# A change to a kernel

A Trainium2 kernel in Tile for eight cores. Each change is traced through the code before it is run; then its result is given, and at the end why.

## The reference

~~~python
import jax, jax.numpy as jnp
from jax import lax
import numpy as np
D_MODEL = 2048
BATCH = 1
SEQ = 256
DEPTH = 1
N_MIXERS = 2
N_A_LAYERS = (DEPTH + N_MIXERS - 1) // N_MIXERS
N_B_LAYERS = DEPTH // N_MIXERS
HGRN_EXPAND = 128
HGRN_HEADS = D_MODEL // HGRN_EXPAND
HGRN_KEY_DIM = HGRN_HEADS * HGRN_EXPAND
HGRN_HEAD_V = D_MODEL // HGRN_HEADS
CHUNK = 64
CONV_WIDTH = 3
FFN_DIM = 5632
EPS = 1e-6
kernel_name = "bidir_hgrn2_shortconv_convffn_hybrid"
def rmsnorm(x, w):
    x32 = x.astype(jnp.float32)
    y = x32 * lax.rsqrt(jnp.mean(x32 * x32, axis=-1, keepdims=True) + EPS)
    return (y * w.astype(jnp.float32)).astype(x.dtype)
def dwconv3(z, w):
    L = z.shape[1]
    zp = jnp.pad(z, ((0, 0), (1, 1), (0, 0)))
    return w[0] * zp[:, :L] + w[1] * zp[:, 1:L + 1] + w[2] * zp[:, 2:]
def chunked_gated_recurrence(q, k, log_f, v):
    N, H, L, K = q.shape
    V = v.shape[-1]
    n_chunks = L // CHUNK
    def to_chunks(t):
        return t.reshape(N, H, n_chunks, CHUNK, t.shape[-1]).transpose(2, 0, 1, 3, 4)
    causal_in_chunk = jnp.tril(jnp.ones((CHUNK, CHUNK), dtype=bool))[:, :, None]
    def step(S, inp):
        qi, ki, gi, vi = inp
        b = jnp.cumsum(gi, axis=2)
        inter = jnp.einsum('nhtk,nhkv->nhtv', qi * jnp.exp(b), S)
        diff = b[:, :, :, None, :] - b[:, :, None, :, :]
        decay = jnp.exp(jnp.where(causal_in_chunk, diff, -jnp.inf))
        scores = jnp.einsum('nhtk,nhsk,nhtsk->nhts', qi, ki, decay)
        intra = jnp.einsum('nhts,nhsv->nhtv', scores, vi)
        b_last = b[:, :, -1]
        k_dec = ki * jnp.exp(b_last[:, :, None, :] - b)
        S_new = jnp.exp(b_last)[..., None] * S + jnp.einsum('nhck,nhcv->nhkv', k_dec, vi)
        return S_new, inter + intra
    S0 = jnp.zeros((N, H, K, V), jnp.float32)
    _, o = lax.scan(step, S0, (to_chunks(q), to_chunks(k), to_chunks(log_f), to_chunks(v)))
    return o.transpose(1, 2, 0, 3, 4).reshape(N, H, L, V)
def hgrn2_mixer(h, w_in, w_out, g_norm_w, lb_fwd, lb_bwd):
    B_, L, _ = h.shape
    K, D = HGRN_KEY_DIM, D_MODEL
    u = h @ w_in
    q, f_f, f_b, v, g = jnp.split(u, [K, 2 * K, 3 * K, 3 * K + D], axis=-1)
    q = jax.nn.silu(q)
    def gates(f_raw, lb):
        f = lb + (1.0 - lb) * jax.nn.sigmoid(f_raw.astype(jnp.float32))
        return 1.0 - f, jnp.log(f)
    k_f, lf_f = gates(f_f, lb_fwd)
    k_b, lf_b = gates(f_b, lb_bwd)
    def heads(t, d):
        return t.reshape(t.shape[0], L, HGRN_HEADS, d).transpose(0, 2, 1, 3).astype(jnp.float32)
    rev = lambda t: t[:, ::-1]
    qs = heads(jnp.concatenate([q, rev(q)], axis=0), HGRN_EXPAND)
    ks = heads(jnp.concatenate([k_f, rev(k_b)], axis=0), HGRN_EXPAND)
    ls = heads(jnp.concatenate([lf_f, rev(lf_b)], axis=0), HGRN_EXPAND)
    vs = heads(jnp.concatenate([v, rev(v)], axis=0), HGRN_HEAD_V)
    o = chunked_gated_recurrence(qs, ks, ls, vs)
    o = o[:B_] + o[B_:, :, ::-1]
    o = o.transpose(0, 2, 1, 3)
    gh = g.reshape(B_, L, HGRN_HEADS, HGRN_HEAD_V)
    o = rmsnorm(o, g_norm_w) * jax.nn.silu(gh.astype(jnp.float32))
    return o.reshape(B_, L, D).astype(h.dtype) @ w_out
def short_conv_mixer(h, w_in, w_conv, w_out):
    u = h @ w_in
    gate_b, gate_c, x_in = jnp.split(u, 3, axis=-1)
    z = dwconv3(gate_c * x_in, w_conv)
    return (gate_b * z) @ w_out
def conv_ffn(h, w_in, w_conv, w_out):
    up = dwconv3(h @ w_in, w_conv)
    gate, val = jnp.split(up, 2, axis=-1)
    return (jax.nn.silu(gate) * val) @ w_out
def setup_float32(seed: int = 0) -> dict:
    key = jax.random.key(0)
    ks = jax.random.split(key, 16)
    D, K, F = D_MODEL, HGRN_KEY_DIM, FFN_DIM
    nrm = lambda k, shape, scale: jax.random.normal(k, shape, jnp.float32) * scale
    return {
        "x": nrm(ks[0], (BATCH, SEQ, D), 1.0),
        "hgrn_w_in": nrm(ks[1], (N_A_LAYERS, D, 3 * K + 2 * D), D ** -0.5),
        "hgrn_w_out": nrm(ks[2], (N_A_LAYERS, D, D), D ** -0.5),
        "hgrn_gnorm": 1.0 + nrm(ks[3], (N_A_LAYERS, HGRN_HEAD_V), 0.02),
        "hgrn_lower_bounds": nrm(ks[4], (2, N_A_LAYERS, K), 1.0),
        "sconv_w_in": nrm(ks[5], (N_B_LAYERS, D, 3 * D), D ** -0.5),
        "sconv_w_conv": nrm(ks[6], (N_B_LAYERS, CONV_WIDTH, D), CONV_WIDTH ** -0.5),
        "sconv_w_out": nrm(ks[7], (N_B_LAYERS, D, D), D ** -0.5),
        "ffn_w_in": nrm(ks[8], (DEPTH, D, 2 * F), D ** -0.5),
        "ffn_w_conv": nrm(ks[9], (DEPTH, CONV_WIDTH, 2 * F), CONV_WIDTH ** -0.5),
        "ffn_w_out": nrm(ks[10], (DEPTH, F, D), F ** -0.5),
        "norm_pre_mix": 1.0 + nrm(ks[11], (DEPTH, D), 0.02),
        "norm_post_mix": 1.0 + nrm(ks[12], (DEPTH, D), 0.02),
        "norm_pre_ffn": 1.0 + nrm(ks[13], (DEPTH, D), 0.02),
        "norm_post_ffn": 1.0 + nrm(ks[14], (DEPTH, D), 0.02),
    }
def reference_float32(x, hgrn_w_in, hgrn_w_out, hgrn_gnorm, hgrn_lower_bounds,
              sconv_w_in, sconv_w_conv, sconv_w_out,
              ffn_w_in, ffn_w_conv, ffn_w_out,
              norm_pre_mix, norm_post_mix, norm_pre_ffn, norm_post_ffn):
    lb = jnp.cumsum(jax.nn.softmax(hgrn_lower_bounds.astype(jnp.float32), axis=1), axis=1)
    lb = lb - lb[:, :1]
    for i in range(DEPTH):
        j = i // N_MIXERS
        h = rmsnorm(x, norm_pre_mix[i])
        if i % N_MIXERS == 0:
            m = hgrn2_mixer(h, hgrn_w_in[j], hgrn_w_out[j], hgrn_gnorm[j], lb[0, j], lb[1, j])
        else:
            m = short_conv_mixer(h, sconv_w_in[j], sconv_w_conv[j], sconv_w_out[j])
        x = x + rmsnorm(m, norm_post_mix[i])
        h = rmsnorm(x, norm_pre_ffn[i])
        x = x + rmsnorm(conv_ffn(h, ffn_w_in[i], ffn_w_conv[i], ffn_w_out[i]), norm_post_ffn[i])
    return x
_drawn_inputs = setup_float32
def setup_float32(seed=0):
    import zlib
    import numpy as np
    out = dict(_drawn_inputs(seed))
    spreads = {}
    factors = {'hgrn_gnorm': 3.392, 'norm_post_mix': 3.532, 'norm_pre_ffn': 3.352, 'norm_post_ffn': 4.829}
    for name, (base, spread) in spreads.items():
        noise = np.random.default_rng([zlib.crc32(name.encode()), seed]).standard_normal(out[name].shape)
        drawn = base * np.exp(spread * noise) if base else spread * noise
        out[name] = __import__('jax').numpy.asarray(drawn.astype(out[name].dtype))
    for name, factor in factors.items():
        out[name] = (out[name] * factor).astype(out[name].dtype)
    return out
def setup_inputs():
    return {k: jnp.asarray(v).astype(jnp.bfloat16) for k, v in setup_float32(0).items()}
def reference(**inputs):
    out = reference_float32(**{k: v.astype(jnp.float32) for k, v in inputs.items()})
    return jax.tree.map(lambda v: v.astype(jnp.bfloat16), out)
~~~

## The kernel

This version passes the check below. Parts that the changes do not touch are left out, as marked.

~~~python
import dataclasses
import ml_dtypes
import numpy as np
import concourse.bass as bass
import concourse.tile as tile
from concourse import mybir
BF = mybir.dt.bfloat16
F32 = mybir.dt.float32
AF = mybir.ActivationFunctionType
ALU = mybir.AluOpType
AX = mybir.AxisListType
GROUPS = [list(range(8))]
D = 2048
SEQ = 256
FFN = 5632
FL = FFN // 8
# ... lines 17 to 31 left out
def _segment_table():
    t = np.arange(128)
    out = np.zeros((128, 9, 128), np.float32)
    def fill(slot, h, parity):
        for col in range(128):
            blk = col // h
            lo, hi = blk * h, blk * h + h
            odd = (blk % 2) if parity is None else parity
            out[(t >= lo) & (t <= col) if odd else (t > col) & (t < hi), slot, col] = 1.0
    for slot, lvl in LEVELS:
        fill(slot, 1 << lvl, None)
    fill(4, 128, 0)
    fill(8, 128, 1)
    return out.reshape(128, -1).astype(ml_dtypes.bfloat16)
def _block_masks():
    m = np.zeros((128, 5, 32), np.float32)
    full = np.zeros((128, 128), np.float32)
    for p in range(128):
        s = p % 32
        for lvl in range(5):
            h = 1 << lvl
            for t in range(32):
# ... lines 54 to 56 left out
                if t_odd != s_odd:
                    m[p, lvl, t] = 1.0
# ... lines 59 to 69 left out
def kernel(tc: tile.TileContext, ins: dict, outs: list) -> None:
# ... lines 71 to 76 left out
    x2d = ins["x"][0]
    w_in = ins["hgrn_w_in"][0]
    w_out = ins["hgrn_w_out"][0]
    f_in = ins["ffn_w_in"][0]
    f_out = ins["ffn_w_out"][0]
    f_cv = ins["ffn_w_conv"][0]
    mult, add = ALU.mult, ALU.add
    sync_edge = mybir.DependencyInfo(mybir.DependencyClass.Sync, mybir.DependencyReason.DATA)
    with (
        tc.tile_pool(name="const", bufs=1) as cst,
        tc.tile_pool(name="keep", bufs=1) as kp,
        tc.psum_pool(name="banks", bufs=1) as pp,
    ):
# ... lines 90 to 99 left out
        rowsC = cst.tile([6, FL], BF, name="rowsC")
# ... lines 101 to 118 left out
        wO1 = kp.tile([128, 16, 256], BF, name="wO1")
        wFA = kp.tile([128, 16, 2, 384], BF, name="wFA")
        wFB = kp.tile([128, 16, 2, 320], BF, name="wFB")
        wFm = kp.tile([128, 16, 2, 64], BF, name="wFm")
        wG = kp.tile([128, 8, 5, 256], BF, name="wG")
        wG2 = kp.tile([128, 4, 256], BF, name="wG2")
        malls = [kp.tile([128, 8, (T + 1) // 2 * 2], F32, name=f"mall{hf}") for hf, (_, T) in enumerate(HALVES)]
        stalls = [kp.tile([128, 8, 8], F32, name=f"stall{hf}") for hf in range(2)]
        msts = [kp.tile([128, 2, 4], F32, name=f"mst{hf}") for hf in range(2)]
        mms = [kp.tile([128, (T + 1) // 2 * 2], F32, name=f"mm{hf}") for hf, (_, T) in enumerate(HALVES)]
        sps = [kp.tile([128, 2, 4, T], BF, name=f"sp{hf}") for hf, (_, T) in enumerate(HALVES)]
        yall = [kp.tile([128, 8, SEQ], BF, name=f"yall{i}") for i in range(2)]
        def rsqrt(dst, src, scale=1.0):
            nc.scalar.activation(dst, src, AF.Ln, scale=scale, bias=epst[0 : src.shape[0], :])
            return nc.scalar.activation(dst, dst, AF.Exp, scale=-0.5)
        xv = x2d.rearrange("(g p) d -> p g d", p=128)
        wv = w_in.rearrange("(c p) (s n) -> p c s n", p=128, s=5)
        def stat_mm(pst, hf, ct, ks, first):
            t0, T = HALVES[hf]
            nj = NJ[hf]
            for j in range(2):
                lo = 0 if j == 0 else T - nj
                for k in ks:
                    nc.tensor.matmul(pst[0:nj, j, k : k + 1], sps[hf][:, ct, k, lo : lo + nj], (mean2 if k == 1 else mean1)[:], start=first and j == 0 and k == ks[0], stop=ct == 1, skip_group_check=True)
        def ffw(c, j):
            if j < 10:
                w, k = (wFA, j % 5) if j % 5 < 3 else (wFB, j % 5 - 3)
                return w[:, c, j // 5, k * 128 : k * 128 + 128]
            return wFm[:, c].rearrange("p s n -> p (s n)")
        def pair(jj):
            return (jj, jj + 5) if jj < 5 else (10,)
        T0 = HALVES[0][1]
        def input_term(cs):
            for c in cs:
# ... lines 153 to 165 stand in the diff
            load_x(nc.scalar, 0, 1)
            load_x(nc.scalar, 1, 1)
            load_x(nc.scalar, 2, 2)
            tc.keep_in_program_order(nc.scalar.preload_act_table_set("natural_log_exp_and_others"))
            nc.sync.dma_start(rowsA[:], ins["norm_pre_mix"][0].rearrange("(c p) -> c p", p=128))
            nc.sync.dma_start(ident[:], idn_c[:, :])
            pid = nc.sync.partition_id()
            for i in range(4):
                for s in range(2):
                    load_w(wA[:, 4 * i : 4 * i + 4, s], 1 + s, i)
                if i < 2:
                    load_x(nc.sync, 2 * i + 4, 2)
            nc.sync.dma_start(segt[:, 0], seg_c[:, :].rearrange("p (b c) -> p b c", b=9))
            for i in range(4):
                load_w(wB[:, 4 * i : 4 * i + 4], 0, i)
            nc.sync.dma_start(xo[:], xv[:, :, bass.ds(pid * 256, 256)])
            nc.sync.dma_start(mskt[:], msk_c[:, :])
            for s in (1, 0):
                for i in range(4):
                    load_w(wC[:, 4 * i : 4 * i + 4, s], 3 + s, i)
            for i in range(4):
                nc.sync.dma_start(wO1[:, 4 * i : 4 * i + 4], w_out.rearrange("(c p) n -> p c n", p=128)[:, 4 * i : 4 * i + 4])
            fv = f_in.rearrange("(c p) (s n) -> p c s n", p=128, s=2)
            wfd = []
            for w, off, n in ((wFA, 0, 384), (wFB, 384, 320)):
                for i in range(16):
                    wfd.append(nc.sync.dma_start(w[:, i], fv[:, i, :, bass.ds(pid * FL + off, n)]))
            for r in range(8):
                wfd.append(nc.sync.dma_start(wG[:, r], f_out[r * FL : r * FL + 640, :].rearrange("(j p) n -> p j n", p=128)))
            for i in range(2):
                wfd.append(nc.sync.dma_start(wG2[64 * i : 64 * i + 64], f_out.rearrange("(r a q) n -> a q r n", a=2, q=FL)[i, 640:704]))
            for i in range(16, len(wfd)):
                tc.add_manual_dep(wfd[i].ins, wfd[i - 4 if i < 32 else i - 3].ins.name, sync_edge, reason="short queue")
            def hold(i, ins):
                tc.add_manual_dep(wfd[i].ins, ins.ins.name, sync_edge, reason="exchange first")
            nc.gpsimd.memset(epst[:], EPS)
            for m in mms + msts:
                nc.gpsimd.memset(m[:], 0.0)
            nc.gpsimd.memset(mean1[:], 1.0 / D)
            nc.gpsimd.memset(mean2[:], 2.0 / D)
            nc.gpsimd.memset(onesb[:], 1.0)
            nc.gpsimd.memset(onesf[:], 1.0)
            pidg = nc.gpsimd.partition_id()
            nc.gpsimd.dma_start(rowsB[0:16, :], ins["norm_pre_ffn"][0].rearrange("(c p) -> c p", p=128))
            nc.gpsimd.dma_start(rowsB[16:18, :], ins["norm_post_mix"][0].rearrange("(c p) -> c p", p=128))
            nc.gpsimd.dma_start(rowsB[18:20, :], ins["norm_pre_ffn"][0].rearrange("(c p) -> c p", p=128)[bass.ds(pidg * 2, 2), :])
            nc.gpsimd.dma_start(rowsB[20:21, :], ins["hgrn_gnorm"][:, :])
            nc.gpsimd.dma_start(rowsC[:], f_cv.rearrange("t (s n) -> (t s) n", s=2)[:, bass.ds(pidg * FL, FL)])
            nc.gpsimd.dma_start(nwb[:], ins["norm_post_ffn"][0].partition_broadcast(128))
            nc.gpsimd.dma_start(par[:], par_c[bass.ds(pidg, 1), :, :].rearrange("o p k -> (o p) k"))
            def pick(ap, h, odd):
                return ap.rearrange("p d (b two h) -> p d b two h", two=2, h=h)[:, :, :, odd, :]
            for slot, lvl in LEVELS + ((4, 7), (8, 7)):
                h = 1 << lvl
                for odd in range(2):
                    if h == 128:
                        if odd != (slot == 8):
                            continue
                        a, b, c = segt[:, 1, slot], segt[:, 0, slot], ident[:]
                    else:
                        a, b, c = (pick(v, h, odd)[:, 0] for v in (segt[:, 1, slot : slot + 1], segt[:, 0, slot : slot + 1], ident[:].unsqueeze(1)))
                    nc.gpsimd.tensor_tensor(a, b, c, ALU.subtract if odd else add)
            xw0 = s1.tile([128, 16, SEQ], BF, name="xw0")
            junk = s1.tile([128, 128], BF, name="junk")
            ssq0 = cst.tile([128, 2], F32, name="ssq0")
            r0 = cst.tile([128, 2], F32, name="r0")
# ... lines 232 to 237 left out
            qr = s1.tile([128, 2, 256], BF, name="qr")
            vs = wBf[:, 0:512].rearrange("p (g n) -> p g n", g=2)
            Gt = wBf[:, 512:1024].rearrange("p (g n) -> p g n", g=2)
            S = [s1.tile([128, 3, 256], BF, name=f"S{i}") for i in range(2)]
            kd = s1.tile([128, 2, 256], BF, name="kd")
            AT = wBf[:, 1024:2048].rearrange("p (a b c) -> p a b c", a=2, b=2)
            spread = [s1.tile([128, 2, 4, 32], BF, name=f"spread{i}") for i in range(2)]
            comp = s1.tile([128, 2, 2, 32], BF, name="comp")
            yr = [s1.tile([128, 2, 128], BF, name=f"yr{i}") for i in range(2)]
            ysb = [s1.tile([128, SEQ], BF, name=f"ysb{i}") for i in range(2)]
            with tc.tile_pool(name="tmp", bufs=2) as tp:
# ... lines 249 to 254 left out
                for c2 in range(8):
                    pt = bank(TR, [128, 2, 256], BF, "pt")
                    for cc in range(2):
                        for g in range(2):
                            c = 2 * c2 + cc
                            nc.tensor.transpose(pt[:, cc, g * 128 : g * 128 + 128], xr[g][:, c * 128 : c * 128 + 128], ident[:])
                    nc.vector.tensor_copy(xT[:, 2 * c2 : 2 * c2 + 2, :], pt[:])
                    for cc in range(2):
                        c = 2 * c2 + cc
                        nc.vector.tensor_scalar(xw0[:, c, :], xT[:, c, :], colsA[:, c : c + 1], None, mult)
                pr1 = bank(TR, [128, 22], BF, "pr1")
# ... lines 266 to 272 stand in the diff
                for c in range(16):
                    for g in range(2):
                        nc.tensor.matmul(pf[g][:], xw0[:, c, g * 128 : g * 128 + 128], wA[:, c].rearrange("p s n -> p (s n)"), start=c == 0, stop=c == 15)
                nc.vector.tensor_mul(w12[:], colsB[:, 16:18], colsB[:, 18:20])
                for c in range(16):
                    nc.vector.tensor_scalar(xT[:, c, :], xT[:, c, :], colsB[:, c : c + 1], None, mult)
                pr2 = bank(TR, [128, 7, 8], BF, "pr2")
                for j in range(7):
                    lo = j * 128 if j < 6 else 576
                    n = min(128, FL - lo)
                    nc.tensor.transpose(pr2[0:n, j, 0:6], rowsC[:, lo : lo + n], ident[0:6, 0:6])
# ... lines 284 to 286 left out
                es = {}
                def proj(dst, w, lo, hi):
                    for i in range(lo, hi):
                        c, g = i // 2, i % 2
                        nc.tensor.matmul(dst[:, g, :], xw0[:, c, g * 128 : g * 128 + 128], w(c), start=i == 0, stop=c == 15, skip_group_check=True)
                def work():
                    for i in range(32):
                        nc.tensor.matmul(pg[:, i % 2, :], xw0[:, i // 2, (i % 2) * 128 : (i % 2) * 128 + 128], wC[:, i // 2, 1, :], start=i == 0, stop=i // 2 == 15, skip_group_check=True)
                        yield 2
                    for hd in range(2):
                        pv = bank(2 - hd, [128, 2, 128], F32, f"pv{hd}")
# ... lines 298 to 305 stand in the diff
                    n = min(n, left[0])
                    left[0] -= n
                    if not it:
                        it.append(work())
                    while n > 0:
                        n -= next(it[0])
                def silu_a(key, ps):
                    for g in range(2):
                        k = 2048 + 256 * (2 * "qg".index(key) + g)
                        e = scr[:, k : k + 256]
                        es[key, g] = e
                        nc.scalar.activation(e, ps[:, g, :], AF.Exp, scale=nr0[:, g : g + 1])
                        nc.vector.tensor_scalar(e, e, BIG, 1.0, ALU.min, add)
                def silu_b(key):
                    for g in range(2):
                        nc.scalar.activation(es[key, g], es[key, g], AF.Ln)
                def silu_c(key, ps, dst):
# ... lines 323 to 334 stand in the diff
                        for g in range(2):
                            nc.tensor.transpose(pk[:, 1 - d, g * 128 : g * 128 + 128], kr[:, g, d * 256 + hd * 128 : d * 256 + hd * 128 + 128], ident[:])
                    nc.vector.tensor_copy(S[hd][:, 0:3:2, :], pk[:])
                    nc.gpsimd.tensor_add(kd[:, hd, :], S[hd][:, 0, :], S[hd][:, 2, :])
                def queries(hd):
                    pqt = bank(TR, [128, 256], BF, "pqt")
                    for g in range(2):
# ... lines 342 to 371 stand in the diff
                    nc.vector.tensor_mul(prod[:], pc[:], mskt[:, 0:160].rearrange("p (l t) -> p l t", t=32).unsqueeze(1).to_broadcast([128, 2, 5, 32]))
                    with nc.allow_low_precision("masked terms, one per row"):
# ... lines 374 to 393 stand in the diff
                    af = AT[:, hd].rearrange("p a b -> p (a b)")
                    nc.scalar.copy(af[:, 128:384], paf[:, 128:384])
                    ad = af.rearrange("p (a b) -> p a b", b=128)[:, 0:4:3, :]
                    pd_ = paf.rearrange("p (a b) -> p a b", b=128)[:, 0:4:3, :]
                    nc.vector.tensor_mul(ad, pd_, mskt[:, 160:288].unsqueeze(1).to_broadcast([128, 2, 128]))
                    nc.vector.tensor_add(ad, ad, spread[hd][:].rearrange("p g j t -> p g (j t)"))
                def heads_out(hd, sg):
                    for g in range(2):
                        nc.tensor.matmul(po[hd][:, g, :], AT[:, hd, sg, g * 128 : g * 128 + 128], vs[:, sg, hd * 128 : hd * 128 + 128], start=g + sg == 0, stop=sg == 1, skip_group_check=True)
                def head_scale(hd):
                    so = tp.tile([128, 2], F32, name="so", tag="so")
                    for g in range(2):
                        nc.scalar.activation(junk[:, 0:128], po[hd][:, g, :], AF.Square, scale=128**-0.5, accum_out=so[:, g : g + 1])
# ... lines 407 to 414 left out
                def send_y(hd, py):
# ... lines 416 to 418 left out
                    with tc.collective(replica_groups=GROUPS, shared_outs=[yall[hd][:]], sems=1, stream=f"y{hd}") as cc:
                        inc = cc.remote_dma_broadcast_einops(yall[hd][:], ysb[hd][:], remote_sem=cc.sems[0], repeat="R p t -> S p R t")
                        cc.wait_inc(cc.sems[0], inc, acquire=[yall[hd][:]])
                ET = mybir.EngineType
                with tc.manual_schedule(engines={ET.PE, ET.Activation, ET.DVE}):
                    pq = bank(3, [128, 2, 256], F32, "pq")
                    ev = [scr[:, 512 * g : 512 * g + 512] for g in range(2)]
                    uv = [scr[:, 1024 + 512 * g : 1536 + 512 * g] for g in range(2)]
                    for g in range(2):
                        nc.scalar.activation(ev[g], pf[g][:], AF.Exp, scale=nr0[:, g : g + 1])
                        nc.vector.tensor_scalar(uv[g], ev[g], BIG, 1.0, ALU.min, add)
                    for g in range(2):
                        nc.scalar.activation(uv[g], uv[g], AF.Ln)
                        nc.vector.tensor_copy(L[:, g, :], uv[g])
                    for g in range(2):
                        nc.scalar.activation(uv[g], uv[g], AF.Exp, scale=-1.0)
# ... lines 435 to 488 stand in the diff
                        nc.gpsimd.tensor_mul(Gt[:, g, :], Gt[:, g, :], es["g", g])
                    for hf, (t0, T) in enumerate(HALVES):
                        nj = NJ[hf]
                        pst = bank(TR, [128, 2, 4], F32, "pst")
# ... lines 493 to 505 stand in the diff
                    for sg in range(2):
                        heads_out(1, sg)
                    head_scale(1)
                    pb0 = bank(5, [128, 2, 136], F32, "pb0")
                    input_term(range(0, 4))
                    py1 = turned(1)
                    send_y(1, py1)
        with (
            tc.tile_pool(name="stage2", bufs=1) as s2,
            tc.tile_pool(name="tmp2", bufs=2) as tp,
        ):
# ... lines 517 to 519 left out
            for hf, (t0, T) in enumerate(HALVES):
                acts.append(s2.tile([128, 6, 128], BF, name=f"act{hf}"))
                aalls.append(s2.tile([128, 8, 6, 128], BF, name=f"aall{hf}"))
            if True:
                mws = [s2.tile([128, 2, T], BF, name=f"mw{hf}") for hf, (_, T) in enumerate(HALVES)]
# ... lines 525 to 534 left out
                def wout(head, hf, ct):
                    t0, T = HALVES[hf]
                    for r in range(8):
                        nc.tensor.matmul(pms[hf][ct][:, 0:T], wO1[:, 2 * r + head, ct * 128 : ct * 128 + 128], yall[head][:, r, t0 : t0 + T], start=head + r == 0, stop=head == 1 and r == 7, skip_group_check=True)
                def payload(hf):
                    t0, T = HALVES[hf]
                    for ct in range(2):
# ... lines 542 to 544 left out
                        else:
                            nc.scalar.mul(msg, pms[hf][ct][:, 0:T], w12[:, ct : ct + 1])
                    with tc.collective(replica_groups=GROUPS, shared_outs=[malls[hf][:]], sems=1, stream=f"m{hf}") as cc:
                        inc = cc.remote_dma_broadcast_einops(malls[hf][:], mms[hf][:], remote_sem=cc.sems[0], repeat="R p t -> S p R t")
                        cc.wait_inc(cc.sems[0], inc, acquire=[malls[hf][:]])
                def post(hf):
                    t0, T = HALVES[hf]
                    sp, mw = sps[hf], mws[hf]
                    for ct in (1, 0):
# ... lines 554 to 556 left out
                        else:
                            nc.scalar.mul(mw[:, ct, :], pms[hf][ct][:, 0:T], wp)
                        nc.scalar.activation(sp[:, ct, 0, :], pms[hf][ct][:, 0:T], AF.Square)
# ... lines 560 to 562 left out
                def share(hf):
# ... lines 564 to 569 left out
                    with tc.collective(replica_groups=GROUPS, shared_outs=[stalls[hf][:]], sems=1, stream=f"s{hf}") as cc:
                        inc = cc.remote_dma_broadcast_einops(stalls[hf][:], mst[:].rearrange("p j k -> p (j k)"), remote_sem=cc.sems[0], repeat="R p t -> S p R t")
# ... lines 572 to 574 left out
                for hf, (t0, T) in enumerate(HALVES):
                    st_.append(s2.tile([65, 2, 4], F32, name=f"st{hf}"))
                    rr_.append(s2.tile([65, 2, 2], F32, name=f"rr{hf}"))
                    dg1_.append(s2.tile([65, 2, 65], BF, name=f"dg1{hf}"))
                    dg2_.append(s2.tile([65, 2, 65], F32, name=f"dg2{hf}"))
                    r1b_.append(s2.tile([128, T], BF, name=f"r1b{hf}"))
                    r2s.append(s2.tile([128, T], F32, name=f"r2{hf}"))
                    h2s.append(s2.tile([128, 16, T], BF, name=f"h2{hf}"))
# ... lines 583 to 591 left out
                def norm_a2(hf):
# ... lines 593 to 599 left out
                    for j in range(2):
                        lo = 0 if j == 0 else T - nj
                        nc.tensor.matmul(pb[:, lo : lo + nj], onesb[0:nj, :], dg1[0:nj, j, 0:nj], start=True, stop=True, skip_group_check=True)
# ... lines 603 to 617 left out
                def norm_c(hf):
# ... lines 619 to 624 left out
                    for j in range(2):
                        lo = 0 if j == 0 else T - nj
                        nc.tensor.matmul(pb[:, lo : lo + nj], onesf[0:nj, :], dg2[0:nj, j, 0:nj], start=True, stop=True, skip_group_check=True)
                    nc.scalar.copy(r2s[hf][:], pb[:])
                def mixed(i):
                    nc.scalar.copy(wFm[:, 4 * i : 4 * i + 4], wFB[:, 4 * i : 4 * i + 4, :, 256:320])
                def tap(j, t):
                    return cols2[:, j % 5, 2 * t + j // 5 : 2 * t + j // 5 + 1] if j < 10 else colsm[:, t : t + 1]
                def glue(hf, jj):
# ... lines 634 to 637 left out
                    for i, j in enumerate(js):
                        for t in range(2):
                            nc.scalar.mul(cv[t][:, i, :], z[:, j, a0 + t : a0 + t + 128], tap(j, t))
# ... lines 641 to 651 left out
                def send(hf, j0, j1):
                    a, al = acts[hf], aalls[hf]
                    with tc.collective(replica_groups=GROUPS, shared_outs=[al[:, :, j0:j1, :]], sems=1, stream=f"a{hf}{j0}") as cc:
                        inc = cc.remote_dma_broadcast_einops(al[:, :, j0:j1, :], a[:, j0:j1, :], remote_sem=cc.sems[0], repeat="R p j t -> S p R j t")
# ... lines 656 to 661 left out
                def up(hf, jj):
                    T = HALVES[hf][1]
                    pz = bank(ZB, [128, 2, 136], F32, "pz")
                    for i, j in enumerate(pair(jj)):
                        for c in range(16):
                            nc.tensor.matmul(pz[:, i, 0:T], ffw(c, j), h2s[hf][:, c, :], start=c + i == 0, stop=c == 15, skip_group_check=True)
                    scale_rows(hf, jj, pz)
                    glue(hf, jj)
                with tc.manual_schedule(engines={ET.PE, ET.Activation, ET.DVE}):
                    pa0 = bank(3, [128, 2, 136], F32, "pa0")
# ... lines 672 to 689 left out
                    for c in range(16):
                        for i, j in enumerate(pair(0)):
                            nc.tensor.matmul(pa0[:, i, 0:T0], ffw(c, j), mview(malls[0][:], 0)[:, c // 2, c % 2, :], start=c + i == 0, stop=c == 15, skip_group_check=True)
# ... lines 693 to 695 left out
                    def part(cs):
                        for c in cs:
                            for k in range(2):
                                for i, j in enumerate(pair(1 + k)):
                                    nc.tensor.matmul(pz[k][:, i, 0:T0], ffw(c, j), h2s[0][:, c, :], start=c + i == 0, stop=c == 15, skip_group_check=True)
# ... lines 701 to 715 left out
                    nc.vector.tensor_mul(za[:], pa0[:, :, 0:T0], r1b_[0][:].unsqueeze(1).to_broadcast(row))
                    nc.vector.tensor_add(za[:], za[:], b0[:])
                    nc.vector.tensor_mul(z[:, 0:6:5, 1 : 1 + T0], za[:], r2s[0][:].unsqueeze(1).to_broadcast(row))
                    norm_c(1)
                    for k in range(2):
                        piece(1, 2 * k, 2)
# ... lines 722 to 731 stand in the diff
                for jj in range(3, 6):
                    up(0, jj)
                send(0, 3, 6)
                x1r = s2.tile([128, 2, 256], BF, name="x1r")
                x1all = s2.tile([128, 8, 2, 256], BF, name="x1all")
# ... lines 737 to 741 left out
                with tc.collective(replica_groups=GROUPS, shared_outs=[x1all[:]], sems=1, stream="x1") as cc:
                    inc = cc.remote_dma_broadcast_einops(x1all[:], x1r[:], remote_sem=cc.sems[0], repeat="R p g t -> S p R g t")
# ... lines 744 to 759 left out
                def down(hf, n, pf2, js):
                    al = aalls[hf]
                    cs = slice(128 * n, 128 * n + 128)
                    for j in js:
                        for r in range(8 if j < 5 else 4):
                            if j < 5:
                                nc.tensor.matmul(pf2[:], al[:, r, j, :], wG[:, r, j, cs], start=j + r == 0, stop=False)
                            else:
                                nc.tensor.matmul(pf2[:], a5s[hf][:, r, :], wG2[:, r, cs], start=False, stop=r == 3)
                def power(hf, n, pf2):
# ... lines 770 to 773 left out
                    nc.scalar.activation(jk[:], pf2[:], AF.Square, scale=D**-0.5, accum_out=msg[:, 64:65])
                    nc.vector.tensor_mul(msg[:, 0:64].bitcast(BF), pf2[:], nwb[:, cs])
                    with tc.collective(replica_groups=GROUPS, shared_outs=[fin], sems=1, stream=f"f{hf}{n}") as cc:
                        inc = cc.remote_dma_broadcast_einops(fin, msg[:], remote_sem=cc.sems[0], repeat="R p t -> S p R t")
                        cc.wait_inc(cc.sems[0], inc, acquire=[fin])
                def first_sum(hf):
                    fs = nc.vector.tensor_reduce(bias[hf][:], fins[hf][:, 0, :, 64:65].rearrange("p r o -> p (r o)"), AX.X, add)
                    nc.vector.tensor_scalar(bias[hf][:], bias[hf][:], EPS, None, add)
                    for o in outs0 if hf else ():
                        tc.add_manual_dep(o.ins, fs.ins.name, sync_edge, reason="exchange first")
                def finish(hf):
# ... lines 785 to 787 left out
                    nc.scalar.activation(r3[:], r3[:], AF.Exp, scale=-0.5)
                    ob = tp.tile([128, 8, 256], BF, name="ob", tag="ob")
                    def scaled(eng, lo, hi):
                        eng(ob[:, lo:hi, :].rearrange("p r (n t) -> p n r t", n=2), fins[hf][:, :, lo:hi, 0:64].bitcast(BF), r3[:])
                    vmul = lambda o, i, sc: nc.vector.tensor_scalar(o, i, sc, None, mult)
                    scaled(nc.scalar.mul, 7, 8)
                    scaled(nc.scalar.mul, 5, 7)
                    nc.gpsimd.tensor_add(ob[:, 7, :], ob[:, 7, :], x1all[:, 7, hf, :])
                    for lo, hi in ((0, 3), (3, 5)):
                        scaled(vmul, lo, hi)
                        nc.vector.tensor_add(ob[:, lo:hi, :], ob[:, lo:hi, :], x1all[:, lo:hi, hf, :])
                        outs0.append(nc.sync.dma_start(ov[:, hf, lo:hi, :], ob[:, lo:hi, :]))
                    nc.vector.tensor_add(ob[:, 5:7, :], ob[:, 5:7, :], x1all[:, 5:7, hf, :])
                    outs0.append(nc.sync.dma_start(ov[:, hf, 5:8, :], ob[:, 5:8, :]))
# ... lines 802 to 818 left out
~~~

## The check

Each version is built for the chip and then run in the instruction-level simulator with its race detector on. The run must end, and the outputs must be finite and agree with the reference within bounds. A version can fail by a data race, a semaphore race, a deadlock, NaN or inf, wrong values, a read of memory that it has not written, or a refusal by the build. The simulator fills memory that was never written with NaN and refuses most reads of bytes that still belong to an earlier tile. Tile gives a tile its slot at its first write; tiles of one tag take their slots in the order in which the code first writes them, while other ready work may be reordered; a deadlock over slots is found when the kernel is built. The race detector takes semaphore waits and drains, with what follows from them, as order. Queue order serves between TensorE's matmuls and transposes, except in the row-tile case below; on another engine it does not order a compute instruction's write after an earlier compute instruction's read, whatever the distance. It also counts as data races, when nothing orders them, two engines on one PSUM bank and 32-partition quadrant, reads included; two matmuls from different row tiles of one tiling mode into one bank and quadrant; and two Pool instructions in which different Q7 cores both read or both write the same 16 partitions, the cores being counted from each operand's start partition. A wait on an engine's compute instruction covers its earlier compute instructions. Most reads of SBUF or PSUM bytes last written under another tensor's name are refused, padding included.

## Change 1, to the kernel above

~~~diff
--- before.py
+++ after.py
@@ -153,13 +153,14 @@
                 for i, j in enumerate(pair(0)):
                     nc.tensor.matmul(pb0[:, i, 0:T0], ffw(c, j), xT[:, c, 0:T0], start=c + i == 0, stop=c == 15, skip_group_check=True)
         with tc.tile_pool(name="stage1", bufs=1) as s1:
-            E = [s1.tile([128, 3, 9, 256], BF, name=f"E{i}") for i in range(2)]
-            xr = [E[1][:, g, 0:8, :].rearrange("p a b -> p (a b)") for g in range(2)]
+            E = [[s1.tile([128, 3, n, 256], BF, name=f"E{i}{p}") for p, n in enumerate((4, 5))] for i in range(2)]
             wA = s1.tile([128, 16, 2, 256], BF, name="wA")
             wB = s1.tile([128, 16, 256], BF, name="wB")
             wC = s1.tile([128, 16, 2, 256], BF, name="wC")
+            wCf = wC[:].rearrange("p c s n -> p (c s n)").rearrange("p (a g n) -> p a g n", a=2, g=2)
+            xr = [wCf[:, 0, g, :] for g in range(2)]
             def load_x(eng, lo, n):
-                eng.dma_start(E[1][:, 0:2, lo : lo + n, :].rearrange("p g a b -> p g (a b)"), xv[:, :, lo * 256 : (lo + n) * 256])
+                eng.dma_start(wCf[:, 0, :, lo * 256 : (lo + n) * 256], xv[:, :, lo * 256 : (lo + n) * 256])
             def load_w(dst, s, i):
                 nc.sync.dma_start(dst, wv[:, 4 * i : 4 * i + 4, s, bass.ds(pid * 256, 256)])
             nc.vector.memset(zero[:], 0.0)
@@ -266,7 +267,7 @@
                 nc.tensor.transpose(pr1[:, 0:21], rowsB[:], ident[0:21, 0:21])
                 nc.vector.tensor_copy(colsB[:], pr1[:, 0:21])
                 for g in range(2):
-                    nc.scalar.activation(E[0][:, g, 0:8, :].rearrange("p a b -> p (a b)"), xr[g], AF.Square, accum_out=ssq0[:, g : g + 1])
+                    nc.scalar.activation(wCf[:, 1, g, :], xr[g], AF.Square, accum_out=ssq0[:, g : g + 1])
                 rsqrt(r0[:], ssq0[:], 1.0 / D)
                 nc.vector.tensor_scalar(nr0[:], r0[:], -1.0, None, mult)
                 pf = [bank(1 + g, [128, 512], F32, f"pf{g}") for g in range(2)]
@@ -298,8 +299,9 @@
                         for g in range(2):
                             for c in range(16):
                                 nc.tensor.matmul(pv[:, g, :], xw0[:, c, g * 128 : g * 128 + 128], wC[:, c, 0, hd * 128 : hd * 128 + 128], start=g + c == 0, stop=c == 15, skip_group_check=True)
-                                if c == 15:
-                                    nc.scalar.mul(vs[:, g, hd * 128 : hd * 128 + 128], pv[:, g, :], r0[:, g : g + 1])
+                                if c + g == 16:
+                                    for k in range(2):
+                                        nc.scalar.mul(vs[:, k, hd * 128 : hd * 128 + 128], pv[:, k, :], r0[:, k : k + 1])
                                 yield 1
                 left = [128]
                 def fill(n, it=[]):
@@ -323,12 +325,14 @@
                     for g in range(2):
                         nc.scalar.activation(es[key, g], es[key, g], AF.Exp, scale=-1.0)
                         nc.vector.scalar_tensor_tensor(dst[:, g, :], ps[:, g, :], r0[:, g : g + 1], es[key, g], mult, mult)
+                def Ev(hd, slot):
+                    return E[hd][slot > 3][:, :, slot - 4 * (slot > 3), :]
                 def decay(hd, i):
                     part, d, g = i // 4, i // 2 % 2, i % 2
                     lo = 4 * part + (g if part else 0)
                     pd = bank(DB, [128, 4, 128], F32, "pd")
                     nc.tensor.matmul(pd[:], L[:, g, d * 256 + hd * 128 : d * 256 + hd * 128 + 128], segt[:, d, lo : lo + 4, :], start=True, stop=True)
-                    nc.scalar.activation(E[hd][:, 2 - 2 * d, lo : lo + 4, g * 128 : g * 128 + 128], pd[:], AF.Exp, scale=-1.0)
+                    nc.scalar.activation(E[hd][lo > 3][:, 2 - 2 * d, lo - 4 * (lo > 3) : lo + 4 - 4 * (lo > 3), g * 128 : g * 128 + 128], pd[:], AF.Exp, scale=-1.0)
                 def keys(hd):
                     pk = bank(TR, [128, 2, 256], BF, "pk")
                     for d in range(2):
@@ -342,30 +346,28 @@
                         nc.tensor.transpose(pqt[:, g * 128 : g * 128 + 128], qr[:, g, hd * 128 : hd * 128 + 128], ident[:])
                     nc.vector.tensor_copy(S[hd][:, 1, :], pqt[:])
                 def fold(hd, part):
-                    Eh = E[hd]
                     for slot, lvl in LEVELS[0:4] if part == 0 else LEVELS[4:]:
                         h = 1 << lvl
                         eng = nc.gpsimd if slot in (6, 7) else nc.vector
                         for odd in range(2):
                             o = slice(odd, odd + 2) if h < 32 else slice(0, 3, 2)
-                            eng.tensor_mul(pick(Eh[:, o, slot, :], h, odd), pick(Eh[:, 0:3:2, slot, :], h, odd), pick(S[hd][:, 1 - odd : 3 - odd, :], h, odd))
+                            eng.tensor_mul(pick(Ev(hd, slot)[:, o, :], h, odd), pick(Ev(hd, slot)[:, 0:3:2, :], h, odd), pick(S[hd][:, 1 - odd : 3 - odd, :], h, odd))
                     if part:
                         for slot, odd in ((4, 0), (8, 1)):
                             c = odd * 128
-                            nc.vector.tensor_mul(Eh[:, 0:3:2, slot, c : c + 128], Eh[:, 0:3:2, slot, c : c + 128], S[hd][:, 1 - odd : 3 - odd, c : c + 128])
+                            nc.vector.tensor_mul(Ev(hd, slot)[:, 0:3:2, c : c + 128], Ev(hd, slot)[:, 0:3:2, c : c + 128], S[hd][:, 1 - odd : 3 - odd, c : c + 128])
                 def near(hd):
-                    Eh = E[hd]
                     pc = bank(4 + hd, [128, 2, 5, 32], F32, "pc")
                     for g in range(2):
                         for j in range(4):
                             o = g * 128 + j * 32
                             for lvl, slot in enumerate((0, 1, 2, 3, 5)):
-                                v = Eh[:, 0, slot, o : o + 32].rearrange("p (b two h) -> p b two h", two=2, h=1 << lvl)
-                                step = 2 * 9 * 256
+                                v = Ev(hd, slot)[:, 0, o : o + 32].rearrange("p (b two h) -> p b two h", two=2, h=1 << lvl)
+                                step = 2 * 256 * (4 if slot < 4 else 5)
                                 ap = [list(d) for d in v.ap]
                                 ap[2][0] += step
                                 v = dataclasses.replace(v, ap=ap)
-                                nc.tensor.matmul(pc[32 * j : 32 * j + 32, g, lvl, :], Eh[:, 1, slot, o : o + 32], v, start=True, stop=True, skip_group_check=True, tile_position=(0, 32 * j))
+                                nc.tensor.matmul(pc[32 * j : 32 * j + 32, g, lvl, :], Ev(hd, slot)[:, 1, o : o + 32], v, start=True, stop=True, skip_group_check=True, tile_position=(0, 32 * j))
                     return pc
                 def near_sum(hd, pc):
                     prod = tp.tile([128, 2, 5, 32], BF, name="prod", tag="prod")
@@ -374,20 +376,19 @@
                         nc.vector.tensor_reduce(comp[:, hd], prod[:].rearrange("p g l t -> p g t l"), AX.X, add)
                     nc.vector.tensor_mul(spread[hd][:], comp[:, hd].unsqueeze(2).to_broadcast([128, 2, 4, 32]), mskt[:, 288:416].rearrange("p (j t) -> p j t", j=4).unsqueeze(1).to_broadcast([128, 2, 4, 32]))
                 def far(hd):
-                    Eh = E[hd]
                     pa = bank(3 * (1 - hd), [128, 2, 256], F32, "pa")
                     for g in range(2):
                         o = g * 128
                         nc.tensor.matmul(pa[:, g, o : o + 128], kd[:, hd, o : o + 128], S[hd][:, 1, o : o + 128], start=True, stop=True, skip_group_check=True)
-                    nc.tensor.matmul(pa[:, 0, 128:256], Eh[:, 2, 4, 0:128], Eh[:, 2, 8, 128:256], start=True, stop=True, skip_group_check=True)
-                    nc.tensor.matmul(pa[:, 1, 0:128], Eh[:, 0, 8, 128:256], Eh[:, 0, 4, 0:128], start=True, stop=True, skip_group_check=True)
+                    nc.tensor.matmul(pa[:, 0, 128:256], Ev(hd, 4)[:, 2, 0:128], Ev(hd, 8)[:, 2, 128:256], start=True, stop=True, skip_group_check=True)
+                    nc.tensor.matmul(pa[:, 1, 0:128], Ev(hd, 8)[:, 0, 128:256], Ev(hd, 4)[:, 0, 0:128], start=True, stop=True, skip_group_check=True)
                     for slot, h in ((7, 64), (6, 32)):
                         for g in range(2):
                             for lo in range(0, 128, 2 * h):
                                 hi = lo + h
                                 o = g * 128
-                                nc.tensor.matmul(pa[lo:hi, g, o + hi : o + hi + h], Eh[:, 2, slot, o + lo : o + hi], Eh[:, 2, slot, o + hi : o + hi + h], start=True, stop=True, skip_group_check=True, tile_position=(0, lo))
-                                nc.tensor.matmul(pa[hi : hi + h, g, o + lo : o + hi], Eh[:, 0, slot, o + hi : o + hi + h], Eh[:, 0, slot, o + lo : o + hi], start=True, stop=True, skip_group_check=True, tile_position=(0, hi))
+                                nc.tensor.matmul(pa[lo:hi, g, o + hi : o + hi + h], Ev(hd, slot)[:, 2, o + lo : o + hi], Ev(hd, slot)[:, 2, o + hi : o + hi + h], start=True, stop=True, skip_group_check=True, tile_position=(0, lo))
+                                nc.tensor.matmul(pa[hi : hi + h, g, o + lo : o + hi], Ev(hd, slot)[:, 0, o + hi : o + hi + h], Ev(hd, slot)[:, 0, o + lo : o + hi], start=True, stop=True, skip_group_check=True, tile_position=(0, hi))
                     return pa
                 def far_sum(hd, pa):
                     paf = pa[:].rearrange("p a b -> p (a b)")
@@ -435,54 +436,53 @@
                         nc.vector.scalar_tensor_tensor(kr[:, g, :], ev[g], BIG, uv[g], ALU.min, mult)
                     wq = lambda c: wB[:, c, :]
                     pg = bank(0, [128, 2, 256], F32, "pg")
-                    proj(pq, wq, 0, 20)
+                    proj(pq, wq, 0, 19)
                     decay(0, 0)
                     decay(0, 1)
-                    proj(pq, wq, 20, 32)
-                    silu_a("q", pq)
+                    decay(0, 2)
                     pxo = bank(TR, [128, 2, 256], BF, "pxo")
                     for ct in range(2):
                         for g in range(2):
                             nc.tensor.transpose(pxo[:, ct, g * 128 : g * 128 + 128], xo[:, g, ct * 128 : ct * 128 + 128], ident[:])
                     nc.vector.tensor_copy(xoT[:], pxo[:])
-                    decay(0, 2)
+                    proj(pq, wq, 19, 26)
+                    decay(0, 3)
+                    for hd in range(2):
+                        keys(hd)
+                    proj(pq, wq, 26, 32)
+                    silu_a("q", pq)
                     silu_b("q")
-                    keys(0)
-                    keys(1)
+                    fill(2)
+                    decay(0, 4)
                     silu_c("q", pq, qr)
-                    decay(0, 3)
-                    for i in range(4, 6):
+                    for i in range(5, 7):
                         fill(6)
                         decay(0, i)
-                    fill(4)
+                    fill(6)
                     for hd in range(2):
                         queries(hd)
-                    decay(0, 6)
-                    fill(4)
                     decay(0, 7)
                     fold(0, 0)
                     fold(0, 1)
                     for i in range(8):
-                        fill(4)
+                        fill(6)
                         decay(1, i)
                         if i == 3:
                             fold(1, 0)
                     for hf, (t0, T) in enumerate(HALVES):
                         nc.gpsimd.tensor_mul(sps[hf][:, :, 3, :], xoT[:, :, t0 : t0 + T], xoT[:, :, t0 : t0 + T])
-                    fill(64 - 128 + left[0])
+                    pc0 = near(0)
+                    near_sum(0, pc0)
+                    fold(1, 1)
                     silu_a("g", pg)
+                    silu_b("g")
+                    pa0 = far(0)
+                    fill(22)
+                    for g in range(2):
+                        nc.scalar.activation(es["g", g], es["g", g], AF.Exp, scale=-1.0)
+                    far_sum(0, pa0)
                     for g in range(2):
                         nc.scalar.mul(Gt[:, g, :], pg[:, g, :], r0[:, g : g + 1])
-                    silu_b("g")
-                    for g in range(2):
-                        nc.scalar.activation(es["g", g], es["g", g], AF.Exp, scale=-1.0)
-                    pc0 = near(0)
-                    fill(16)
-                    pa0 = far(0)
-                    fold(1, 1)
-                    near_sum(0, pc0)
-                    fill(16)
-                    far_sum(0, pa0)
                     pc1 = near(1)
                     near_sum(1, pc1)
                     for g in range(2):
@@ -493,13 +493,12 @@
                         for ct in range(2):
                             stat_mm(pst, hf, ct, (3,), ct == 0)
                         nc.vector.tensor_copy(msts[hf][0:nj, :, 3], pst[0:nj, :, 3])
-                    fill(16)
+                    fill(left[0])
                     pa1 = far(1)
                     po = [bank(4 - hd, [128, 2, 128], F32, "po") for hd in range(2)]
                     for sg in range(2):
                         heads_out(0, sg)
                     head_scale(0)
-                    fill(left[0])
                     far_sum(1, pa1)
                     py0 = turned(0)
                     send_y(0, py0)
@@ -722,10 +721,10 @@
                         scale_rows(0, 1 + k, pz[k])
                     for k in range(2, 4):
                         piece(1, 2 * k, 2)
+                    for i in range(4):
+                        mixed(i)
                 for jj in range(3):
                     glue(0, jj)
-                for i in range(4):
-                    mixed(i)
                 resid(0)
                 resid(1)
                 send(0, 0, 3)
~~~

### Trace

1. The diff, hunk by hunk.
 - Hunk 1: `E` becomes, per head, two tiles of 4 and 5 slots. `xr` and `load_x` move from `E[1]` to `wCf`, a flat view of `wC`.
 - Hunk 2: the output of the `AF.Square` pass moves from `E[0]` to `wCf[:, 1, g, :]`.
 - Hunk 3: `vs` is evacuated from banks 2 and 1 once per head, at `c + g == 16`.
 - Hunk 4: `Ev` is added; `decay` addresses the split tiles.
 - Hunk 5: `fold` and `near` use `Ev`, with a new hand-made step.
 - Hunk 6: `far` uses `Ev`; bank 3 or 0.
 - Hunk 7: reordering of `proj`, `decay`, `keys`, `queries`, `near`, `far`, and new `fill` counts.
 - Hunk 8: one `fill(left[0])` before `far(1)`.
 - Hunk 9: `mixed` moves inside the manual schedule.

2. Hunk 1, sizes. `wC` is [128, 16, 2, 256], 8192 elements per partition. `wCf` splits it as a=2, g=2, n=2048. So `xr[0]` is elements 0 to 2047, `xr[1]` is 2048 to 4095, and the Square outputs lie at 4096 to 8191. In terms of `wC[:, c, s, n]`, where one c takes 512 elements, `xr` covers c = 0..7 and the squares cover c = 8..15. `load_x(eng, lo, n)` writes columns lo*256 to (lo+n)*256 of both g. The calls are (0,1), (1,1), (2,2) on the scalar queue and (4,2), (6,2) on sync, which together fill all 2048 columns. The tiles of `E` total 27 rows of 256 per head as before, so space does not grow.

3. Who else writes `wC`, and when? The unchanged lines `for s in (1, 0):` / `for i in range(4):` / `load_w(wC[:, 4 * i : 4 * i + 4, s], 3 + s, i)` write all 16 c and both s. They are traced in the sync block, after all the `load_x` calls. The first read of `xr` comes much later in the code: `nc.tensor.transpose(pt[:, cc, g * 128 : g * 128 + 128], xr[g][:, c * 128 : c * 128 + 128], ident[:])`. Question: does the transpose see x or the weights?

4. Tile records dependences in the order of the code. The sequence on elements 0 to 4095 is: `load_x` writes, `load_w` into `wC` writes, transpose reads. The second write gets a wait on the first, and the read gets a wait on the second. By hand, first trip: c2=0, cc=0, g=0 reads `xr[0][:, 0:128]`, which is `wC[:, 0, 0, 0:128]`, last written by the load with s=0, i=0. A middle trip, c=8, g=0: elements 1024 to 1151, `wC[:, 2, 0, 0:128]`, also s=0, i=0. Last trip, c=15, g=1: elements 2048+1920 to 4095, `wC[:, 7, 1, 128:256]`, last written by s=1, i=1. Each one is a slice of `hgrn_w_in`. So `xT` and `xw0` hold transposed weights, not x. The suspicion is followed to a failure.

5. Could a left-out line copy or reload x before the transposes? The diff neither moves nor removes the printed `wC` loads, and the printed definition of `xr` is the operand of the transposes. Nothing printed writes x into `wC` after the weights. In the former code `xr` lay in `E[1]`, which no load in that block overwrote, so the order of the loads was harmless there.

6. Hunk 2. `nc.scalar.activation(wCf[:, 1, g, :], xr[g], AF.Square, ...)` comes after the `wC` loads too. It overwrites c = 8..15 of `wC`, the second half of the g and v weights. `work()` later reads `wC[:, i // 2, 1, :]` for i = 16..31, and `wC[:, c, 0, ...]` for c = 8..15. These receive squares. This is a second fault of values. `ssq0` is the sum of squared weights, so `r0` is wrong as well.

7. Is a race or a refused read met first? Every pair here lies under one tensor, `wC`, and is ordered by Tile's semaphores: load to load, load to transpose, load to Square, Square to matmul. All bytes of `wC` were written, under its own name. No NaN is evident: weights of scale near 0.02 give sums of squares near 1 over 2048 columns, `Ln` gets a positive argument, and the Exp results are clamped by `ALU.min` with `BIG`.

8. Hunk 3. `c + g == 16` holds only at g=1, c=15, the last matmul of a head, so both k are complete then. `heads_out(0, sg)` follows `fill(left[0])`, so all of `vs` is written first. Closed.

9. Hunk 4. For i=0..3, lo=0, giving E[hd][0] slots 0:4. For part 1, g=0 gives lo=4, tile 1 slots 0:4; g=1 gives lo=5, slots 1:5. Slot 4 at columns 128:256 and slot 8 at 0:128 are never written. `fold` reads slot 4 at 0:128 and slot 8 at 128:256, and `far` likewise. Closed.

10. Hunks 5 and 6. In `near`, the row stride of tile 0 is 4*256 and of tile 1 is 5*256. The step 2*256*4 or 2*256*5 reaches row 2, as intended for slots 0..3 and for slot 5. The step remains along the free dimension, which the Trainium skill allows for every dim after dim 0. The operands of `far` match the old ones in row and column.

11. Hunks 7 and 8, counts. `work` yields 32*2 + 64*1 = 128. Fills before `silu_a("g", pg)`: 2 + 12 + 6 + 8*6 = 68, and `pg` is complete at 64. Then 22 makes 90, and `left[0]` is 38. `proj` runs 0..19, 19..26, 26..32 without a gap. Bank 3 passes from `pq` to `pa0` after `silu_c`. Bank 0 passes from `pg` to `pa1` after the `Gt` multiply, which precedes `far(1)`. No use of an old tile follows the successor's first write on these banks.

12. Hunk 9. `mixed(i)` writes `wFm` by scalar copies before the first printed `up` that uses it, `up(0, 3)`, reaches j=10 at jj=5. Closed.

13. Weighing. Steps 4 and 6 hold on every schedule, since the order comes from the code and Tile enforces it. The mixer then works on its own weights instead of x and on half-clobbered g and v weights. The first failure to expect is a finite output that misses the reference.

Verdict before the run: it gives wrong values (chance of passing: 4 in 100).

### Result

The version gave wrong values.

~~~text
AssertionError: relative error 1.393182e+00 > 2e-2
assert 1.3931820293737691 < 0.02
~~~

## Trying a fix

Steps 4 and 6 found it: the early `load_w(wC[...])` calls overwrite x before its transposes, and the squares then spoil c = 8..15, hence 1.393182e+00 against 2e-2. The loads must be traced after the last read of `xr` and the last square.

~~~diff
--- before.py
+++ after.py
@@ -182,7 +182,4 @@
             nc.sync.dma_start(xo[:], xv[:, :, bass.ds(pid * 256, 256)])
             nc.sync.dma_start(mskt[:], msk_c[:, :])
-            for s in (1, 0):
-                for i in range(4):
-                    load_w(wC[:, 4 * i : 4 * i + 4, s], 3 + s, i)
             for i in range(4):
                 nc.sync.dma_start(wO1[:, 4 * i : 4 * i + 4], w_out.rearrange("(c p) n -> p c n", p=128)[:, 4 * i : 4 * i + 4])
@@ -269,4 +266,7 @@
                 for g in range(2):
                     nc.scalar.activation(wCf[:, 1, g, :], xr[g], AF.Square, accum_out=ssq0[:, g : g + 1])
+                for s in (1, 0):
+                    for i in range(4):
+                        load_w(wC[:, 4 * i : 4 * i + 4, s], 3 + s, i)
                 rsqrt(r0[:], ssq0[:], 1.0 / D)
                 nc.vector.tensor_scalar(nr0[:], r0[:], -1.0, None, mult)
~~~

The transposes and squares now see x, and the eight loads wait for them before `work()` reads weights. No byte is added. The sync queue issues these loads later, but the printed dependences form no cycle through them. The remaining risk is a fault the wrong values hid, likely `mixed` inside the manual schedule if a left-out `hold` delays `wFB`, or a bank handed over too early. Chance of passing: 84 in 100.

The patched version deadlocked.

~~~text
concourse.bass_interp.DeadlockException: Deadlock detected!
Core 0, ins I-193, InstDMACopy from kernel.py::190 deadlocked waiting for instruction I-871, InstTensorScalarPtr from kernel.py::417 to complete in instruction I-193
Core 0, ins I-194, InstDMACopy from kernel.py::190 deadlocked waiting for instruction I-193, InstDMACopy from kernel.py::190 to start in instruction I-194
Core 0, ins I-195, InstDMACopy from kernel.py::190 deadlocked waiting for instruction I-194, InstDMACopy from kernel.py::190 to start in instruction I-195
Core 0, ins I-196, InstDMACopy from kernel.py::190 deadlocked waiting for instruction I-900, InstTensorScalarPtr from kernel.py::417 to complete in instruction I-196
Core 0, ins I-200, InstDMACopy from kernel.py::190 deadlocked waiting for instruction I-196, InstDMACopy from 
~~~

### A second try, on top of the first

The first try's cause was right, but its patch fell short: it made a new deadlock. Line 190 counts out as `wfd.append(nc.sync.dma_start(w[:, i], ...))`; 417 is a left-out line in `send_y`. Likely `hold` ties I-193 and I-196 to the two heads' y (I-871, I-900), while I-194 and I-195 stand behind I-193 on the sync queue. The message is cut after I-200. The moved wC loads, on that same queue, likely come behind these held loads. But y needs `vs` and `Gt`, hence wC, which closes the circle. A repair must keep the loads after the squares yet not behind the held loads on their queue. The Pool queue, with `pidg` already there, has none of the held loads.

~~~diff
--- before.py
+++ after.py
@@ -268,5 +268,5 @@
                 for s in (1, 0):
                     for i in range(4):
-                        load_w(wC[:, 4 * i : 4 * i + 4, s], 3 + s, i)
+                        nc.gpsimd.dma_start(wC[:, 4 * i : 4 * i + 4, s], wv[:, 4 * i : 4 * i + 4, 3 + s, bass.ds(pidg * 256, 256)])
                 rsqrt(r0[:], ssq0[:], 1.0 / D)
                 nc.vector.tensor_scalar(nr0[:], r0[:], -1.0, None, mult)
~~~

The Pool loads wait for x's transposes and squares, and every Pool instruction that needs their weights depends on them in Tile, so none can precede them. The held sync loads no longer stand before them. Each load has 512 runs of 512 bytes, 32 data pairs per DMA engine, small for the descriptor space. The remaining risk is a hidden fault in the reordered heads or in `mixed`. Chance of passing: 82 in 100.

The patched version passed the check.

The last run confirms that the queue of the `wC` loads closed the deadlock, and that the values agree with the loads traced after the squares. The patch cures the fault, in the simulator alone (the patched version was not run on a chip). Which left-out lines call `hold` was guessed at. It gives up the early issue of these loads; Pool work behind them waits for the squares. The first forecast's "form no cycle through them" held for printed dependences only.

## Why change 1 failed

Tile takes its dependences from the order in which the code writes the accesses. It cannot know that a load written before the reads of x was meant to follow them, since both go through views of `wC`. Before the change `xr` lay in `E[1]` and the squares in `E[0]`, which none of these loads touched, so the place of the `wC` loads in the code was harmless.

The first try added a second fault. A DMA held by a wait also holds the DMAs behind it on its issuing queue. So loads must not stand there if the held DMA waits, through other instructions, for what they bring. Before that try the `wC` loads were traced ahead of the held ones.

A chip would be harmed by the first fault too: the program itself asks for this order, so it would compute on the weights (not run).

The trace in hindsight. The forecast was right. Steps 3 and 4 decided it; step 6 adds the overwritten half of the weights, part of the same fault.

The recounts hold: element 1024 is `wC[:, 2, 0, 0:128]`, the last read is `wC[:, 7, 1, 128:256]`, and 68 of 128 work units are filled before `silu_a("g", pg)`, leaving 38 after 22 more.

One detail in step 12 is false: `up(0, 3)` does not use `wFm`, since `pair(3)` is (3, 8) and `ffw` takes both from `wFB`. The first printed `up` that uses it is `up(0, 5)`, with j = 10. That call too stands after `mixed`, so the step's conclusion holds.

Step 5 touched left-out lines and rested on printed ones. The pass of the patched version bears out the conclusions on the split `E`, `vs`, the fills and `mixed` taken together, in the simulator; none of them was tested alone.

To carry over. When a buffer is moved into space that another tile's loads fill, check that those loads stand in the code after the last use of the buffer, scratch writes included, since Tile takes dependences in code order and will faithfully order the wrong data. When such loads are then moved later, check also which held DMAs would stand before them on their queue.
